# A change to a kernel

A Trainium2 kernel in Tile. Each change is traced through the code before it is run; then its result is given, and at the end why.

## The inputs

From the reference program:

~~~python
D_MODEL = 1024
BATCH = 1
SEQ = 2048
DEPTH = 1
GRID_W = 64
CTX_LEN = 256
HG_DK = 128
HG_HEADS = (D_MODEL // 2) // HG_DK
HG_DV = (D_MODEL // 2) // HG_HEADS
HG_WIDTH = HG_HEADS * HG_DV
RET_HEADS = 4
RET_DK = (D_MODEL // 2) // RET_HEADS
RET_DV = RET_DK
RET_WIDTH = RET_HEADS * RET_DV
MIX_WIDTH = HG_WIDTH + RET_WIDTH
CHUNK = 64
D_FF = ((8 * D_MODEL // 3 + 127) // 128) * 128
CONV_W = 3
ROPE_THETA = 10000.0
EPS = 1e-6
IN_SIZES = (HG_HEADS * HG_DK, HG_WIDTH, HG_HEADS * HG_DK, HG_HEADS * HG_DK, HG_WIDTH,
            RET_HEADS * RET_DK, RET_HEADS * RET_DK, RET_WIDTH, RET_WIDTH)
IN_WIDTH = sum(IN_SIZES)
IN_OFFSETS = tuple(sum(IN_SIZES[:i + 1]) for i in range(len(IN_SIZES) - 1))
kernel_name = 'hymba_hgrn2_retention_convffn_dit_block'
_drawn_inputs = setup_inputs
def setup_inputs(seed: int = 0) -> dict:
    key = jax.random.key(seed)
    ks = jax.random.split(key, 19)
    f32 = jnp.float32
    def nrm(k, shape, s):
        return jax.random.normal(k, shape, f32) * s
    x = nrm(ks[0], (BATCH, SEQ, D_MODEL), 1.0)
    c = nrm(ks[1], (BATCH, D_MODEL), 1.0)
    ctx = nrm(ks[2], (BATCH, CTX_LEN, D_MODEL), 1.0)
    c_ctx = nrm(ks[3], (D_MODEL,), 1.0)
    w_mod = nrm(ks[4], (DEPTH, D_MODEL, 6 * D_MODEL), 0.5 * D_MODEL ** -0.5)
    b_mod = nrm(ks[5], (DEPTH, 6 * D_MODEL), 0.02)
    norm1_g = 1.0 + nrm(ks[6], (DEPTH, D_MODEL), 0.02)
    w_in = nrm(ks[7], (DEPTH, D_MODEL, IN_WIDTH), D_MODEL ** -0.5)
    hgrn_lb = nrm(ks[8], (2, DEPTH + 1, HG_HEADS * HG_DK), 0.1)
    hgrn_norm_g = 1.0 + nrm(ks[9], (DEPTH, HG_WIDTH), 0.02)
    base = jnp.log(2.0 ** (5.0 + jnp.arange(RET_HEADS, dtype=f32)) - 1.0)
    ret_decay = base + nrm(ks[10], (DEPTH, 2, RET_HEADS), 0.01)
    ret_norm_g = 1.0 + nrm(ks[11], (DEPTH, RET_WIDTH), 0.02)
    w_out = nrm(ks[12], (DEPTH, MIX_WIDTH, D_MODEL), MIX_WIDTH ** -0.5)
    norm2_g = 1.0 + nrm(ks[13], (DEPTH, D_MODEL), 0.02)
    w_up = nrm(ks[14], (DEPTH, D_MODEL, 2 * D_FF), D_MODEL ** -0.5)
    conv_w = nrm(ks[15], (DEPTH, CONV_W, D_FF), CONV_W ** -0.5)
    conv_b = nrm(ks[16], (DEPTH, D_FF), 0.01)
    w_down = nrm(ks[17], (DEPTH, D_FF, D_MODEL), D_FF ** -0.5)
    final_g = 1.0 + nrm(ks[18], (D_MODEL,), 0.02)
    return {'x': x, 'c': c, 'ctx': ctx, 'c_ctx': c_ctx, 'w_mod': w_mod, 'b_mod': b_mod,
            'norm1_g': norm1_g, 'w_in': w_in, 'hgrn_lb': hgrn_lb, 'hgrn_norm_g': hgrn_norm_g,
            'ret_decay': ret_decay, 'ret_norm_g': ret_norm_g, 'w_out': w_out, 'norm2_g': norm2_g,
            'w_up': w_up, 'conv_w': conv_w, 'conv_b': conv_b, 'w_down': w_down, 'final_g': final_g}
def setup_inputs(seed=0):
    import zlib
    import numpy as np
    out = dict(_drawn_inputs(seed))
    spreads = {}
    factors = {'ctx': 3.39,
     'c_ctx': 3.307,
     'norm1_g': 5.401,
     'hgrn_lb': 3.385,
     'hgrn_norm_g': 8.0,
     'ret_norm_g': 8.0,
     'norm2_g': 8.0,
     'conv_b': 8.0,
     'final_g': 2.899}
    for name, (base, spread) in spreads.items():
        noise = np.random.default_rng([zlib.crc32(name.encode()), seed]).standard_normal(out[name].shape)
        drawn = base * np.exp(spread * noise) if base else spread * noise
        out[name] = __import__('jax').numpy.asarray(drawn.astype(out[name].dtype))
    for name, factor in factors.items():
        out[name] = (out[name] * factor).astype(out[name].dtype)
    return out
~~~

## The kernel

This version passes the check below. Parts that the changes do not touch are left out, as marked.

~~~python
from contextlib import ExitStack
from itertools import chain
import numpy as np
import concourse.bass as bass
import concourse.tile as tile
from concourse import mybir
F32 = mybir.dt.float32
F16 = mybir.dt.float16
BF16 = mybir.dt.bfloat16
I32 = mybir.dt.int32
U8 = mybir.dt.uint8
AF = mybir.ActivationFunctionType
ALU = mybir.AluOpType
PSUM = bass.MemoryType.PSUM
P = 128
SEQ = 2048
D = 1024
KT = D // P
G = 512
NG = SEQ // G
CT = 256
# ... lines 22 to 31 left out
V_N1, V_N2, V_LB, V_HN, V_RN, V_BM = 0, 8, 16, 32, 36, 40
NV = 88
KEPT = ("K0", "K1", "Q0", "Q1", "FG", "KTt", "ou0")
BANKS = dict(pj=3, sc=2, tu=3)
BUFS = dict(z=14, vg=7, q=4, wr=2, xs=3, Kl=KL, A=2, gate=NG + 1)
# ... lines 37 to 39 left out
ORDER = 4, 0, 1, 2, 3, 5, 6, 7
def view(t, off, dims):
    return bass.AP(t.tensor, t.offset + off, [t.ap[0]] + dims)
class Kern:
    def __init__(self, ctx, tc, I, out, dbg=None):
        self.ctx, self.tc, self.nc, self.I, self.out = ctx, tc, tc.nc, I, out
# ... lines 46 to 62 left out
        return self.psum.tile(shape, F32, tag=tag, bufs=BANKS[tag], name=name)
# ... lines 64 to 86 left out
    def allmax(self, col, tag="tu"):
# ... lines 88 to 92 left out
        self.nc.tensor.matmul(o, view(self.ones[0:1], 0, [[0, P]]), m, start=True, stop=True, skip_group_check=True)
        return o
    def setup(self):
        nc, tc, ctx, I = self.nc, self.tc, self.ctx, self.I
        self.psum = ctx.enter_context(tc.tile_pool(name="psum", bufs=1, space=PSUM))
        self.cp = cp = ctx.enter_context(tc.tile_pool(name="const", bufs=1))
        self.wp = ctx.enter_context(tc.tile_pool(name="weights", bufs=1))
        self.kp = ctx.enter_context(tc.tile_pool(name="kept", bufs=1))
        dp = ctx.enter_context(tc.tile_pool(name="dram", bufs=1, space=bass.MemoryType.DRAM))
        self.mixd = [dp.tile([P, SEQ], F32, name=f"mixd{k}") for k in range(KT)]
        self.x1d = [dp.tile([P, D], F32, name=f"x1d{i}") for i in range(SEQ // P)]
# ... lines 104 to 106 left out
        self.mp = self.mixctx.enter_context(tc.tile_pool(name="mix", bufs=1))
        self.ep = ep = self.mixctx.enter_context(tc.tile_pool(name="early", bufs=1, side="right"))
# ... lines 109 to 117 left out
        self.onesq = view(self.ones, 0, [[0, P]])
        self.dqx = cp.tile([P, 2], F32, name="dqx")
        self.xx = cp.tile([P, 1], F32, name="xx")
        self.sv = cp.tile([P, NV], F32, name="sv")
        self.cw = cp.tile([P, 4 * NF], F32, name="cw")
        self.modT = cp.tile([P, 2, 48], F32, name="modT")
# ... lines 124 to 126 left out
        self.silc = ep.tile([P, KT], F32, name="silc")
# ... lines 128 to 131 left out
        sc = mp.tile([2 * KT, P], F32, tag="Kl", bufs=KL, name="s_c")
# ... lines 133 to 137 left out
        self.W0, self.items0 = self.head_weights(ORDER[0], True)
        self.mod_loads()
        s2 = mp.tile([NV, P], F32, tag="Kl", bufs=KL, name="s2")
        for v, n, src in ((V_BM, 48, I["b_mod"].rearrange("o (a p) -> (o a) p", p=P)),
                          (V_N1, 8, I["norm1_g"].rearrange("o (a p) -> (o a) p", p=P)),
                          (V_LB, 16, I["hgrn_lb"].rearrange("d l (a p) -> (d l a) p", p=P)),
# ... lines 144 to 149 left out
        q.dma_start(s1[3 * NF:], I["conv_b"].rearrange("o (a p) -> (o a) p", p=P))
        p0 = self.ps("tu", [P, P], "p0")
        nc.tensor.transpose(p0[:, :16], sc, self.ident[:16, :16])
        cc = p0[:, :16].rearrange("p (d k) -> p k d", d=2)
        si = self.silb[:, :, :2]
        nc.scalar.activation(si, cc, AF.Sigmoid)
        nc.vector.tensor_tensor(si, si, cc, ALU.mult)
        nc.vector.tensor_copy(self.silc, self.silb[:, :, 0])
        nc.vector.tensor_reduce(self.sel, view(self.ident, 0, [[1, 2], [B, P // B]]), mybir.AxisListType.X, ALU.add)
        self.smalls = s2, s1
        self.ret_consts()
    def small_vectors(self):
        nc = self.nc
        s2, s1 = self.smalls
        p2 = self.ps("tu", [P, P], "p2")
        nc.tensor.transpose(p2[:, :NV], s2, self.ident[:NV, :NV])
        nc.vector.tensor_copy(self.sv[:, :NV], p2[:, :NV])
        p1 = self.ps("tu", [P, P], "p1")
        nc.tensor.transpose(p1[:, :4 * NF], s1, self.ident[:4 * NF, :4 * NF])
        nc.vector.tensor_copy(self.cw, p1[:, :4 * NF])
        mf = self.mp.tile([P, 5 * B], F32, tag="Kl", bufs=KL, name="mf")
        nc.gpsimd.dma_start(mf, self.I["masks"])
        nc.vector.tensor_copy(self.masks, mf)
    def lower_bounds(self):
        nc = self.nc
        a = view(self.sv, V_LB, [[8, 2], [1, 4]])
        b = view(self.sv, V_LB + 4, [[8, 2], [1, 4]])
        tmp = self.mp.tile([P, 24], F32, tag="Tb", bufs=1, name="tmp")
        m = tmp[:, 0:8].rearrange("p (d h) -> p d h", d=2)
        e = tmp[:, 8:24].rearrange("p (s d h) -> p s d h", s=2, d=2)
        nc.vector.tensor_tensor(m, a, b, ALU.max)
        nc.vector.tensor_tensor(e[:, 0], a, m, ALU.subtract)
        nc.vector.tensor_tensor(e[:, 1], b, m, ALU.subtract)
        nc.scalar.activation(e, e, AF.Exp)
        nc.vector.tensor_tensor(m, e[:, 0], e[:, 1], ALU.add)
# ... lines 185 to 191 stand in the diff
            nc.scalar.copy(rs, rows)
            rows = rs
        ps = self.ps("tu", [P, 4, 2], "modt_ps")
        for j in range(4):
# ... lines 196 to 202 stand in the diff
        wsrc = self.I["w_mod"][0].rearrange("(k p) n -> p k n", p=P)
        self.wm = []
        for j4, places in ((2, ("hx",) * 4), (3, ("hx",) * 4), (0, KEPT[:4]), (1, ("FG", "KTt", "ou0", "ou1"))):
            for k, tag in zip(range(0, KT, 2), places):
                w = self.slot_tile([P, 2, 512], F32, tag, "wm")
                nc.sync.dma_start(w, wsrc[:, k:k + 2, 512 * j4:512 * j4 + 512])
                self.wm += [(j4, k + i, w[:, i]) for i in range(2)]
            if j4 == 3:
                place = [h.rearrange("p k a t -> p (k a t)").bitcast(F32) for h in self.hc]
                place.append(self.slot_tile([P, G], F32, "qs", "x3"))
                self.x3 = self.load_rows(NG - 1, place)
            if j4 == 3:
                self.items0[0][0]()
    def mod_first(self):
        nc = self.nc
        for j4, k, w in self.wm:
            if k == 0:
                ps = self.ps("sc", [P, 512], "mod_ps")
            q = k % 4 * B
            nc.tensor.matmul(ps[q:q + B], self.silb[:, k], w, start=k < 4, stop=k >= 4, skip_group_check=True)
            if k == KT - 1:
# ... lines 224 to 241 stand in the diff
                    if k0 + kk == 0:
                        ins = nc.vector.tensor_scalar(acc, w[kk], c, None, ALU.mult)
# ... lines 244 to 250 stand in the diff
        for comp in self.loaded:
            comp()
        now, self.todo = self.todo[:n], self.todo[n:]
        for load, _ in now:
            if load:
                load()
        self.loaded = [c for _, c in now]
    def slot_tile(self, shape, dt, tag, name):
        if tag == "hx":
            return self.ep.tile(shape, dt, tag=tag, bufs=RING, name=name)
        pool = self.wp if tag in ("z", "vg", "q", "wr") else self.kp if tag in KEPT else self.fp if tag[0] in "xy" else self.mp
        return pool.tile(shape, dt, tag=tag, bufs=BUFS.get(tag, 1), name=name)
    def modulation(self, cpool, pool, gain, sc, sh, dqcol, room=1.0):
        nc = self.nc
        n = gain.shape[-1]
        shp = list(sc.shape)
        A = cpool.tile(shp, F32, name=f"A{dqcol}")
        B = cpool.tile(shp, F32, name=f"B{dqcol}")
        U = pool.tile(shp, F32, tag="ra", bufs=4, name="modu")
        nc.vector.tensor_scalar(U, sc, 1.0, None, ALU.add)
        nc.vector.tensor_tensor(U, U, gain, ALU.mult)
        j = pool.tile(shp, F32, tag="ra", bufs=4, name="modj")
        q = pool.tile([P, 2], F32, tag="wdq", bufs=4, name="modq")
        ax = mybir.AxisListType.XY if len(shp) == 3 else mybir.AxisListType.X
        for i, (v, n) in enumerate(((U, 2.0 * D), (sh, 2.0))):
            nc.vector.scalar_tensor_tensor(j, v, n * room ** 2, v, ALU.mult, ALU.mult)
            nc.vector.tensor_reduce(q[:, i:i + 1], j, ax, ALU.add)
        if dqcol:
            sb = pool.tile([P, 1], F32, tag="edge", bufs=2, name="sumb")
            nc.vector.tensor_copy(sb, self.allsum(q[:, 1:2]))
            nc.vector.tensor_tensor(self.xx, self.allmax(q[:, 0:1]), sb, ALU.add)
            nc.vector.tensor_scalar(self.xx, self.xx, 1.03 / room ** 2, None, ALU.mult)
        nc.vector.tensor_tensor(q[:, 0:1], q[:, 0:1], q[:, 1:2], ALU.add)
        s, i = self.pow2(self.wp, self.allmax(q[:, 0:1]), 1, "w")
        nc.vector.tensor_copy(self.dqx[:, dqcol:dqcol + 1], i)
# ... lines 286 to 296 left out
    def norm_rows(self, g, xn):
# ... lines 298 to 310 left out
        r = self.rstd(self.mp, ssq[:, :nt], nt, D)
# ... lines 312 to 323 left out
    def first_blocks(self, g, xn, places, bank, early=0):
# ... lines 325 to 339 left out
        for k in range(4):
            for r in range(2):
                kk = k + 4 * r
                tp = self.transposed(xn, kk, bank)
                f = places[2 * k + r]()[:, :2 * n]
# ... lines 345 to 375 left out
    def places(self, tags, name, parts=1):
# ... lines 377 to 386 left out
    def with_blocks(self, proj, blocks):
        for j in range(14):
            next(proj)
            if 0 < j < 6 or j > 7:
                next(blocks, None)
# ... lines 392 to 421 left out
    def unit(self, mm, shape, banks, temps, evac, lin=(None, None), first=False):
# ... lines 423 to 457 left out
        def kept(o, ps, f):
# ... lines 459 to 465 left out
        kept(s0, pa, 0)
# ... lines 467 to 472 left out
        kept(su, pa, 1)
# ... lines 474 to 476 left out
        kept(s6, pc, 1)
# ... lines 478 to 557 left out
    def head_weights(self, h, first=False):
# ... lines 559 to 568 left out
        for nm, tag, cols in want:
            raws, st = [], {}
            def load(cols=cols, raws=raws, tag="wr"):
                for c in cols:
                    raws.append(self.slot_tile([P, KT, P], F32, tag, "raw"))
                    nc.sync.dma_start(raws[-1], src[:, :, c:c + P])
            def start(nm=nm, tag=tag, raws=raws, st=st):
                n = len(raws)
                w = [self.slot_tile([P, 2, 4, P], F16, tag, "w_" + nm) for _ in range(7 if n == 2 else 2)]
# ... lines 578 to 584 left out
                if n == 2:
                    st["steps"] = self.pair_blocks(raws, w, s, neg)
                    next(st["steps"])
# ... lines 588 to 592 left out
            def more(st=st):
                next(st["steps"], None)
                next(st["steps"], None)
            items.append((load, start))
# ... lines 597 to 602 left out
    def decay_gates(self, FG, X, h, n, W):
        nc = self.nc
        w, dq = W["z"]
        def evac(d, half, c, s):
            nc.scalar.activation(FG[:, d, half * n // 2:(half + 1) * n // 2], self.whole(c, s), AF.Sigmoid, scale=dq)
        yield from self.head_unit(*self.fm(w, X, n // 2), evac)
        for d in range(2):
            nc.vector.tensor_scalar(FG[:, d, :n], FG[:, d, :n], self.omlb[:, d, h:h + 1], self.lb[:, d, h:h + 1],
# ... lines 611 to 615 left out
    def hg_context(self, pool, h, W, st):
        nc = self.nc
        n = CT
        FG = self.slot_tile([P, 2 * 2 * CT], F32, "KTt", "cFG")
        T = FG[:, :2 * n].rearrange("p (d t) -> p d t", d=2)
# ... lines 621 to 624 left out
        V = pool.tile([P, 2, P], F32, tag="Kl", bufs=KL, name="cV")
# ... lines 626 to 628 left out
        for lv in LEVELS:
            nb = n // (2 * lv)
            for d, ko, to in ((0, 0, 1), (1, lv, 0)):
                kv = view(KK, d * n + ko, [[2 * lv, nb], [1, lv]])
                tv = view(T, d * (n // lv) + to, [[2, nb], [0, lv]])
                nc.vector.tensor_tensor(kv, kv, tv, ALU.mult)
            T = self.totals(T, Tc if lv == 64 else FG[:, o:o + n // lv].rearrange("p (d t) -> p d t", d=2))
# ... lines 636 to 660 left out
    def hg_proj(self, pool, h, g, W, pr, cur):
        nc = self.nc
        X = self.features(h, g)
        FG = self.slot_tile([P, 2, G], F32, "FG", "FG")
        yield from self.decay_gates(FG, X, h, G, W)
# ... lines 666 to 668 left out
        K, Q = self.kq_tiles()
        nc.vector.tensor_scalar(K, FG, -1.0, 1.0, ALU.mult, ALU.add)
        for d in range(2):
            nc.vector.tensor_tensor(Q[:, d], qs, FG[:, 1 - d], ALU.mult)
        ks = pool.tile([P, G], F32, tag="Kl", bufs=KL, name="ks")
        nc.gpsimd.tensor_tensor(ks, K[:, 0], K[:, 1], ALU.add)
        V = pool.tile([P, 4, P], F32, tag="V", bufs=2, name="V")
# ... lines 676 to 684 left out
        pr.update(FG=FG, K=K, Q=Q, qs=qs, ks=ks, V=V, gate=gate)
    def hg_sweep1(self, pool, h, g, slot, pr, st):
        nc = self.nc
        FG, K, Q, qs, ks, V, gate = (pr[n] for n in ("FG", "K", "Q", "qs", "ks", "V", "gate"))
# ... lines 689 to 691 left out
        sc = self.ps("sc", [P, 4, B], "sd")
# ... lines 693 to 696 left out
        T = FG
        T128 = pool.tile([P, 2, 4], F32, tag=f"T128_{slot}", bufs=1, name="T128")
        for li, lv in enumerate(LEVELS):
            nb = G // (2 * lv)
            near = 2 * lv <= B
            if near:
                Kl = pool.tile([P, G], F32, tag="Kl", bufs=KL, name="Kl")
                nc.scalar.copy(Kl.rearrange("p (b two i) -> p b two i", two=2, i=lv), view(K, 0, [[2 * lv, nb], [G + lv, 2], [1, lv]]))
                sc = self.ps("sc", [P, 4, B], "sc")
                for c, js, o in blocks:
                    qv = view(Q, o, [[2 * lv, B // (2 * lv)], [G + lv, 2], [1, lv]])
                    nc.tensor.matmul(sc[js, c], Kl[:, o:o + B], qv, start=True, stop=True, skip_group_check=True)
            else:
                sc = self.ps("sc", [P, 4, lv], "sf")
# ... lines 711 to 715 left out
            kv = view(K, 0, [[G + lv, 2], [2 * lv, nb], [1, lv]])
            nc.vector.tensor_tensor(kv, kv, view(T, 1, [[G // lv - 1, 2], [2, nb], [0, lv]]), ALU.mult)
# ... lines 718 to 720 left out
            qv = view(Q, 0, [[G + lv, 2], [2 * lv, nb], [1, lv]])
            nc.vector.tensor_tensor(qv, qv, view(Tl, G // lv + 1, [[-G // lv - 1, 2], [2, nb], [0, lv]]), ALU.mult)
            if near:
                nc.vector.copy_predicated(Ad, view(self.masks, li * B, [[0, 4], [1, B]]), sc)
            else:
                for j in range(P // lv):
                    nc.scalar.copy(A[j * lv:(j + 1) * lv, :, (j ^ 1) * lv:((j ^ 1) + 1) * lv], sc[j * lv:(j + 1) * lv])
                if lv == B:
                    for _, js, o in blocks[:P // B]:
# ... lines 730 to 749 left out
        op = self.ps("sc", [P, 4, P], "op")
# ... lines 751 to 796 left out
    def hg_sweep2b(self, pool, h, g, st, own):
        nc = self.nc
        r = st["grp"][g]
        nc.vector.tensor_tensor(r["op"], r["op"], view(r["rs"], 0, [[1, 4], [0, P]]), ALU.mult)
# ... lines 801 to 804 left out
    def weave(self, main, filler, n_main, n_fill):
        done = 0
        for j, _ in enumerate(main):
            while filler is not None and done * n_main < (j + 1) * n_fill:
                done += 1
                if next(filler, self) is self:
                    filler = None
        for _ in filler or ():
            pass
    def step(self, p, i, W, cur, prev, pr):
        pool = self.mp
        g = NG - 1 - i
        slot = i if p % 2 == 0 else NG - 1 - i
        last = p == 2 * NH
        h = None if last else ORDER[p]
        hg = not last and h < NH
        hp = ORDER[p - 1]
# ... lines 822 to 828 left out
        for j in range(3):
            next(main, None)
# ... lines 831 to 840 left out
    def heads(self):
        nc, pool = self.nc, self.mp
        W, items = self.W0, self.items0
        self.mod_first()
        place = [self.gate_tile() for _ in range(4)]
        xc = self.load_rows(None, place)
        self.norm_rows(NG - 1, self.x3)
        for _, comp in items[:4]:
            comp()
        items[4][0]()
        self.mod1 = self.modulation(self.ep, pool, view(self.sv, V_N1, [[0, 2], [1, 8]]), self.modT[:, :, 8:16],
                                    self.modT[:, :, 0:8], 0, 1.3)
        ftags = "Kl", "Kl", "qf0", "qf1", "K0", "Q0"
        for _ in self.first_blocks(NG - 1, self.x3, self.places(ftags, "ftmp"), "pj", 1):
            pass
        for _, comp in items[4:]:
            comp()
        for w, dq in W.values():
            nc.vector.tensor_tensor(dq, dq, self.dqx[:, 0:1], ALU.mult)
        prev, items = None, []
        cur = dict(grp={}, sg={})
        pr = {}
        first = self.ret_proj(pool, ORDER[0] % NH, NG - 1, W, pr, cur, True)
        zq = ("z",) * 7 + ("q",)
        rows = lambda g, tags: self.norm_rows(g, self.load_rows(g, [p() for p in self.places(tags, f"x{g}")]))
        x2 = rows(2, zq)
        for _ in self.with_blocks(first, self.first_blocks(2, x2, self.places(ftags, "ftmp"), "tu")):
            pass
        Wn = W
        for s in range(4 * 2 * NH):
            p, i = divmod(s, NG)
            pn, inn = divmod(s + 1, NG)
            hg = ORDER[p] < NH
            hn = ORDER[pn] if pn < 2 * NH else None
            if i == 0:
                if p < 2 * NH - 1:
# ... lines 877 to 883 stand in the diff
                        while pairs or mods:
                            items += (pairs.pop(0) if pairs else none) + (mods[:2] or none)
                            mods = mods[2:]
                        n = 4
                    self.todo += items
                else:
                    items = self.out_weights()
                    self.todo += items[:5]
                    n = 1
                self.n_tick = n
            if i == NG - 1:
                while self.todo or self.loaded:
                    self.tick(4)
                if p == 2 * NH - 1:
                    self.todo += items[5:]
            blocks = None
            if s == 0:
                for _ in self.first_blocks(None, self.norm_rows(None, xc), self.places(("A", "A", "Ta", "Kl"), "cftmp", 2), "tu"):
                    pass
                blocks = self.first_blocks(1, rows(1, ("ou1", "ou2", "ou3", "q", "qf2")), self.places(zq, "ftmp"), "pj")
            if s == 1:
                blocks = self.first_blocks(0, rows(0, ("ou2", "ou3", "qf2", "gate", "gate", "q")), self.places(zq, "ftmp"), "pj")
                self.lower_bounds()
            prn = {}
            nxt = cur if inn else dict(grp={}, sg={})
            if hn is not None:
                filler = (self.hg_proj if hn < NH else self.ret_proj)(pool, hn % NH, NG - 1 - inn, Wn if inn == 0 else W, prn, nxt, *((True,) if blocks else ()))
                if blocks:
                    filler = self.with_blocks(filler, blocks)
            else:
                filler = chain(self.ret_gate(NH - 1, 0, W, cur), self.ret_gate(NH - 1, 1, W, cur))
            n_fill = 8 if hn is None else 18 if hn < NH else 11 if hn == 2 * NH - 1 else 14
            self.weave(self.step(p, i, W, cur, prev, pr), filler, (14 if hg else 8) + (0 if i else 19 if hg else 10), n_fill)
            pr = prn
            if i == NG - 1:
                prev, W, cur = cur, Wn, nxt
        for i in range(NG):
            self.weave(self.step(2 * NH, i, None, None, prev, None), self.ret_gate(NH - 1, i + 2, W, prev) if i < 2 else None, 3, 4)
            if i == 1:
                self.mixed_pairs(0)
    def ret_loads(self):
        nc, I = self.nc, self.I
        q = nc.scalar
        self.rtmp = tmp = self.mp.tile([P, 44], F32, tag="Ta", bufs=1, name="tmp")
        self.ramp = self.mp.tile([P, 4, P], F32, tag="A", bufs=2, name="ramp")
        src = I["ret_decay"]
        q.dma_start(tmp[:, :8], bass.AP(src.tensor, src.offset, [[0, P], [1, 8]]))
        q.dma_start(tmp[:, 40:44], I["colr"])
        q.dma_start(self.ramp, I["ramp"])
    def ret_consts(self):
        nc, cp = self.nc, self.ep
        tmp, ramp = self.rtmp, self.ramp
        rd, lg, y, u, w = (tmp[:, 8 * j:8 * j + 8] for j in range(5))
        colr = tmp[:, 40:44]
        nc.vector.tensor_scalar(y, rd, -1.0, None, ALU.mult)
        nc.vector.tensor_tensor(y, y, rd, ALU.min)
        nc.scalar.activation(y, y, AF.Exp)
        nc.vector.tensor_scalar(u, y, 1.0, None, ALU.add)
        nc.scalar.activation(lg, u, AF.Ln)
        nc.vector.tensor_scalar(w, u, -1.0, None, ALU.add)
        nc.vector.tensor_tensor(w, y, w, ALU.subtract)
        nc.vector.reciprocal(u, u)
        nc.vector.tensor_tensor(w, w, u, ALU.mult)
        nc.vector.tensor_tensor(lg, lg, w, ALU.add)
        nc.vector.tensor_scalar(rd, rd, 0.0, None, ALU.min)
        nc.vector.tensor_tensor(lg, rd, lg, ALU.subtract)
        self.Dm = cp.tile([P, NH, P], F32, name="Dm")
        self.qd = cp.tile([P, 2, NH], F32, name="qd")
        self.kd = cp.tile([P, 2, NH], F32, name="kd")
        self.cd = cp.tile([P, 2, NH], F32, name="cd")
        nc.scalar.activation(self.cd, lg.rearrange("p (d h) -> p d h", d=2), AF.Exp, scale=float(P))
        e = self.mp.tile([P, 2, P], F32, tag="A", bufs=2, name="re")
        for h in range(NH):
            for d in range(2):
# ... lines 958 to 1003 left out
    def ret_proj(self, pool, h, g, W, pr, cur, first=False):
# ... lines 1005 to 1020 left out
        V = pool.tile([P, 4, P], F32, tag="V", bufs=2, name="rV")
# ... lines 1022 to 1037 left out
        nc.gpsimd.tensor_tensor(pt, pt, view(sin, 0, [[0, 2], [1, G]]), ALU.mult)
        with self.tc.issue_after(self.last.ins):
            nc.vector.tensor_tensor(qk, qk, view(cos, 0, [[0, 2], [1, G]]), ALU.mult)
        nc.vector.tensor_tensor(qk, qk, pt, ALU.add)
        pr.update(qk=qk, V=V)
    def ret_sweep1(self, pool, h, g, slot, pr, st):
        nc = self.nc
        qk, V = pr["qk"], pr["V"]
        sc = self.ps("sc", [P, 4, P], "rsc")
# ... lines 1047 to 1050 left out
        nc.vector.tensor_tensor(A, sc, view(self.Dm, h * P, [[0, 4], [1, P]]), ALU.mult)
# ... lines 1052 to 1059 left out
        op = self.ps("sc", [P, 4, P], "rop")
# ... lines 1061 to 1065 left out
        ob = self.ps("sc", [P, 4, P], "rob")
# ... lines 1067 to 1075 left out
        st["grp"][g] = dict(qf=qf, Uf=Uf, T128=view(self.cd, h, [[NH, 2], [0, 4]]), op=opart)
# ... lines 1077 to 1092 left out
    def broadcast_cols(self, dtile, dst, j0):
        nc = self.nc
        for half in range(2):
            ps = self.ps("tu", [P, 4, P], "bc")
            for j in range(4):
                d = dtile(j)
                nc.vector.tensor_scalar(d, self.ident, self.modT[:, 0, j0 + 4 * half + j:j0 + 4 * half + j + 1], None, ALU.mult)
                nc.tensor.matmul(ps[:, j], view(self.ones, 0, [[0, P]]), d, start=True, stop=True, skip_group_check=True)
            nc.scalar.copy(dst[:, half * 512:half * 512 + 512], ps.rearrange("p j t -> p (j t)"))
    def out_weights(self):
        nc, I = self.nc, self.I
# ... lines 1104 to 1106 left out
        gain = lambda k: self.sv[:, V_HN + k:V_HN + k + 1]
        raws = {}
        def item(k):
            def load():
                raws[k] = self.wp.tile([P, D], F32, tag="wr", bufs=WR, name="wor")
                nc.sync.dma_start(raws[k], I["w_out"][0, k * P:(k + 1) * P])
            def comp():
                if k == 0:
                    self.g1b = self.slot_tile([P, D], F32, "FG", "g1b")
                    dg = self.mp.tile([P, 2, P], F32, tag="Tb", bufs=1, name="diag")
                    self.broadcast_cols(lambda j: dg[:, j % 2], self.g1b, 16)
# ... lines 1118 to 1131 left out
            return load, comp
        return [item(k) for k in range(KT)]
    def mixed_pairs(self, g):
        nc, pool = self.nc, self.kp
        q = pool.tile([P, 1], F32, tag="edge", bufs=2, name="q1")
# ... lines 1137 to 1139 left out
        mm = pool.tile([P, 2], F32, tag="tap", bufs=2, name="mm")
# ... lines 1141 to 1155 left out
        for k0 in range(0, KT, 2):
            f = self.wp.tile([P, 2, G], F32, tag="wr", bufs=WR, name="mxf")
            for kk in range(2):
                k = k0 + kk
# ... lines 1160 to 1163 left out
    def x1_tiles(self, g):
        o = []
        for t in (("FG", "KTt", "ou0", "y6"), ("y11", "y12"), ("y13", "K0", "K1"), ("Q0", "Q1", "FG", "KTt"))[g]:
            n = 2 if t in ("y11", "y12", "y13") else 1
            w = self.slot_tile([P, n, D], F32, t, "x1")
            o += [w[:, i] for i in range(n)]
        return o
    def out_product(self, g):
        nc, I, wo = self.nc, self.I, self.wo
        mp, io = self.mixp[g]
        x1 = self.x1_tiles(g)
        for i in range(4):
# ... lines 1176 to 1188 left out
            nc.vector.tensor_scalar(xi, xi, self.rstd(self.kp, ssq[:, 0:1], 1, D), None, ALU.mult)
        return [(x[:, :512], x[:, 512:]) for x in x1]
    def modulated(self, f, k, xn):
        A2, B2, _ = self.mod2
# ... lines 1193 to 1201 left out
        self.held = [X[m].rearrange("p k a t -> p k (a t)").bitcast(F32) for m in (5, 3)]
# ... lines 1203 to 1208 left out
    def second_norm_b(self, t, xb):
# ... lines 1210 to 1215 left out
        for k in range(4):
            if t == 0:
                f = self.slot_tile([P, 2, G], F32, ("ou0", "FG", "KTt")[k % 3], "ftmp")
                b12, b22 = f[:, 0], f[:, 1]
            else:
                b12, b22 = (self.slot_tile([P, G], F32, "q", "ftmp") for _ in range(2))
# ... lines 1222 to 1226 left out
            pair(X[2][:, k], b22, nc.gpsimd)
            pair(X[4][:, k], b11, nc.vector)
            sub(b12, b22, b12)
            pair(X[6][:, k], b12, nc.gpsimd)
            sub(b22, b22, b11)
            sub(b12, b22, b21)
            pair(X[5][:, k], b22, nc.vector)
            pair(X[3][:, k], b12, nc.vector)
            yield
    def out_proj(self):
        self.mod2 = self.modulation(self.cp, self.kp, self.sv[:, V_N2:V_N2 + 8], self.modT[:, 0, 32:40],
                                    self.modT[:, 0, 24:32], 1, 4.0)
        self.feats = [None, None]
        x0 = self.out_product(0)
        self.mixed_pairs(1)
        self.mixed_pairs(2)
        self.second_norm_a(0, x0)
        x1 = self.out_product(1)
        self.mixed_pairs(3)
        for _ in self.second_norm_b(0, x1):
            pass
        x2 = self.out_product(2)
        self.ffn_setup()
        self.bg = [self.up_weights(0, 0)]
        self.work(99)
        self.second_norm_a(1, x2)
        x3 = self.out_product(3)
        self.bg = [self.second_norm_b(1, x3)]
    def work(self, n):
        while n and self.bg:
            if next(self.bg[0], self) is self:
                self.bg.pop(0)
            else:
                n -= 1
    def ffn_setup(self):
# ... lines 1262 to 1267 stand in the diff
        nc.vector.scalar_tensor_tensor(t, w, -1.0, w, ALU.mult, ALU.max)
        nc.vector.tensor_tensor(self.a2, t[:, :NF], t[:, NF:2 * NF], ALU.add)
        nc.vector.tensor_tensor(self.a2, self.a2, t[:, 2 * NF:], ALU.add)
        nc.vector.tensor_tensor(self.a2, self.a2, self.a2, ALU.mult)
        nc.vector.tensor_scalar(self.a2, self.a2, self.xx, 2.0, ALU.mult, ALU.mult)
        c = self.cw[:, 3 * NF:]
        nc.vector.scalar_tensor_tensor(self.c2, c, 2.0, c, ALU.mult, ALU.mult)
        m = self.modT[:, 1]
        self.sas, self.ias = m[:, :NJ], m[:, NJ:2 * NJ]
        self.wq = m[:, 2 * NJ:4 * NJ], self.sv[:, :2 * NJ]
        self.W = {}
        self.rows = {}
    def up_weights(self, j, ty):
        nc, kp = self.nc, self.kp
        wup = self.I["w_up"][0].rearrange("(k p) n -> p k n", p=P)
        raw = []
        for f in (j, j + NJ):
            r = self.slot_tile([P, KT, P], F32, "wr", "wur")
            nc.sync.dma_start(r, wup[:, :, ty * FF + f * P:ty * FF + (f + 1) * P])
            raw.append(r)
        yield
        W = [self.slot_tile([P, 2, 4, P], F16, "z", "w7") for _ in range(7)]
        ssq = kp.tile([P, 2], F32, tag="ssqw2", bufs=2, name="ssqw")
        sqs = [W[5 + i].rearrange("p a k n -> p (a k n)").bitcast(BF16) for i in range(2)]
        for i in range(2):
            nc.scalar.activation(sqs[i], raw[i].rearrange("p k n -> p (k n)"), AF.Square, scale=4.0, accum_out=ssq[:, i:i + 1])
        yield
        col = self.ps("sc", [P, 2], "col")
        for i in range(2):
            for k in range(KT):
                nc.tensor.matmul(col[:, i:i + 1], sqs[i][:, k * P:(k + 1) * P], self.onesb, start=k == 0 and i == 0,
                                 stop=k == KT - 1 and i == 1, skip_group_check=True)
        s, neg, dq = self.scales(self.allsum(ssq, "sc"), self.dqx[:, 1:2], ("dqz", "dqvg")[ty])
        if ty == 0:
            tap = kp.tile([P, 2, 3], F32, tag="taps", bufs=2, name="taps")
            nc.vector.tensor_scalar(tap, view(self.cw, j, [[NJ, 2], [NF, 3]]), dq, None, ALU.mult)
            row = kp.tile([P, 2], F32, tag="row", bufs=2, name="row")
            nc.vector.scalar_tensor_tensor(row, col, 1.0 / 16, view(self.a2, j, [[NJ, 2]]), ALU.mult, ALU.mult)
            nc.vector.tensor_tensor(row, row, view(self.c2, j, [[NJ, 2]]), ALU.add)
            self.rows[j] = row
            self.W[j, 0] = W, tap
        else:
            row = self.rows.pop(j)
# ... lines 1311 to 1343 left out
    def ffn_unit(self, W, X, evac, odd):
        if odd:
            u, t4 = (self.slot_tile([P, G], F32, "q", "ta") for _ in range(2))
        else:
            ta = self.slot_tile([P, 2, G], F32, "ou0", "ta")
            u, t4 = ta[:, 0], ta[:, 1]
        tb = self.slot_tile([P, G], F32, "xs", "tb")
        mm, shape = self.fm(W, X, G)
        return self.unit(mm, shape, ("pj", "tu"), (u, t4, tb), evac)
    def gate_evac(self, j, t, act, ends):
        nc = self.nc
        tap = self.W[j, 0][1]
        stt = nc.vector.scalar_tensor_tensor
        def evac(f, half, c, s):
# ... lines 1358 to 1365 left out
                ends[f][4] = self.kp.tile([P, 4, 2], F32, tag=f"edge{f}", bufs=2, name="edge")
            edge = ends[f][4]
            nc.scalar.copy(edge[:, n], view(c, 0, [[G - 1, 2]]))
# ... lines 1369 to 1398 left out
    def ahead(self, steps):
        next(steps)
        yield
    def ffn_up(self):
        U = self.up_weights(0, 1)
        self.bg.append(self.ahead(U))
        for j in range(NJ):
# ... lines 1406 to 1409 left out
            for ty in range(2):
                if j + 1 < NJ and ty:
                    self.bg.append(U)
                    U = self.up_weights(j + 1, 1)
                    self.bg.append(self.ahead(U))
                for t in range(2):
                    evac = self.gate_evac(j, t, act, ends) if ty == 0 else self.up_evac(j, t, act)
                    for _ in self.ffn_unit(self.W[j, ty][0], self.feats[t], evac, t):
                        self.work(2)
                    if ty == 0 and t == 0:
                        self.bg += [self.ahead(U)] * (j + 1 < NJ) + [self.down_blocks(j)]
                    if ty == 1:
                        self.bg.append(self.act_pairs(j, t, act[t]))
                if ty == 0:
                    self.work(99)
        self.work(99)
    def down_weights(self, m, n):
        nc = self.nc
        src = self.I["w_down"][0].rearrange("(j p) n -> p j n", p=P)
        tags = (("y0", "y1", "y2"), ("y10", "y11", "y12"))[n % 2]
        W = [self.slot_tile([P, 4, 2, G], F16, tag, "wd") for tag in tags]
        for c, w in enumerate(W):
            j0 = 4 * c
            nj = min(4, NJ - j0)
            b = self.slot_tile([P, 4, G], F32, ("y6", "y13")[c % 2], "wdr")
            if m < 3:
                r, h = ((0, 0), (1, 0), (1, 1))[m]
                nc.sync.dma_start(b[:, :nj], src[:, NJ * r + j0:NJ * r + j0 + nj, h * G:h * G + G])
            else:
                nc.sync.dma_start(b[:, :nj], self.wdd[m][:, j0:j0 + nj])
            for i in range(nj):
                r = self.rj[:, j0 + i:j0 + i + 1]
                nc.scalar.activation(w[:, i, 0], b[:, i], AF.Copy, scale=r)
                nc.vector.scalar_tensor_tensor(w[:, i, 1], b[:, i], r, w[:, i, 0], ALU.mult, ALU.subtract)
                if i % 2:
# ... lines 1445 to 1450 stand in the diff
        for c, tag in enumerate((("y3", "y4", "y5"), ("y7", "y8", "y9"))[n % 2]):
            nj = min(4, NJ - 4 * c)
            x = self.slot_tile([P, 4, 2, G], F16, tag, "actl")
            self.nc.sync.dma_start(x[:, :nj], src[:, 4 * c:4 * c + nj])
            X.append(x)
        return lambda j, q, i: X[j // 4][:, j % 4, q, i * P:i * P + P]
    def ffn_down(self):
        nc, I, kp = self.nc, self.I, self.kp
        q = kp.tile([P, 1], F32, tag="neg", bufs=2, name="qd")
        nc.vector.tensor_tensor(self.wq[0], self.wq[0], self.wq[1], ALU.add)
        nc.vector.tensor_reduce(q, self.wq[0], mybir.AxisListType.X, ALU.max)
        nc.vector.tensor_scalar(q, q, 16.5, None, ALU.mult)
        sd, idn = self.pow2(kp, self.allmax(q, "sc"), 1, "d")
        ndn = kp.tile([P, 1], F32, tag="neg", bufs=2, name="ndn")
        nc.vector.tensor_scalar(ndn, idn, -1.0, None, ALU.mult)
        self.rj = self.ias
        nc.vector.tensor_scalar(self.rj, self.ias, sd, None, ALU.mult)
# ... lines 1468 to 1474 stand in the diff
        def place(a, t, half):
            o = []
            while len(o) < 4:
                tag = halves.pop(0)
                if tag[0] in "KQ":
                    w = self.slot_tile([P, 2, G], F32, tag, "c")
                    o += [w[:, 0], w[:, 1]]
                else:
                    o.append(self.slot_tile([P, G], F32, tag, "c"))
            for i in range(4):
                C[a, t, i, half] = o[i]
        stt = nc.vector.scalar_tensor_tensor
        ssqs = {}
        fs = self.cw[:, :32].rearrange("p (i h) -> p i h", h=2)
        def residual(a, t, i, half):
            c = C[a, t, i, half]
            row = (4 * (2 * t + (a == "B")) + i) * P
            hs = slice(half * G, half * G + G)
            x = self.slot_tile([P, G], F32, "xs", "x1l")
            nc.sync.dma_start(x, self.x1d[row // P][:, hs])
            nc.vector.tensor_tensor(c, c, gb[:, hs], ALU.mult)
            nc.vector.tensor_tensor(c, c, x, ALU.add)
            return c, x, row
        def finish(a, t, i, half, pd=None):
            if pd is None:
                c, x, row = residual(a, t, i, half)
            else:
                c, row = C[a, t, i, half], (4 * (2 * t + (a == "B")) + i) * P
                x = self.slot_tile([P, G], F32, "xs", "x1l")
                nc.vector.tensor_tensor(x, pd, gb[:, :G], ALU.mult)
                nc.vector.tensor_tensor(c, c, x, ALU.add)
            if half:
                ssqs[a, t, i] = fs[:, len(ssqs)]
            ssq = ssqs[a, t, i]
            nc.scalar.activation(x, c, AF.Square, accum_out=ssq[:, half:half + 1])
            if not half:
                nc.gpsimd.tensor_tensor(ssq[:, 0:1], ssq[:, 0:1], ssq[:, 1:2], ALU.add)
                r = self.rstd(kp, ssq[:, 0:1], 1, D)
                for half in (1, 0):
# ... lines 1514 to 1519 stand in the diff
            x = nxt
            if s + 1 < len(loads):
                nxt = self.act_load(loads[s + 1][1], loads[s + 1][2], s + 1)
            if t == 0 and n + 1 < len(order):
                self.bg.append(self.down_weights(order[n + 1], n + 1))
            if m in (0, 5):
                place("A", t, int(m == 5))
            elif m in (6, 4):
                place("B", t, int(m == 4))
            w = self.W[m]
            for i in range(4):
                pd = self.ps(("pj", "tu")[i % 2], [P, G], "pd")
                for j in range(NJ):
                    self.mm3(pd, lambda q: x(j, q, i), lambda q: w(j, q), j == 0, j == NJ - 1)
                A = lambda half: C["A", t, i, half]
                B = lambda half: C["B", t, i, half]
                if m == 0:
                    nc.scalar.activation(A(0), pd, AF.Copy, scale=idn)
                elif m == 5:
                    stt(A(1), pd, idn, A(0), ALU.mult, ALU.add)
                elif m == 1:
                    finish("A", t, i, 0, pd)
                elif m == 2:
                    stt(A(1), pd, idn, A(1), ALU.mult, ALU.add)
                    finish("A", t, i, 1)
                    residual("A", t, i, 0)
                elif m == 6:
                    stt(B(0), pd, idn, A(1), ALU.mult, ALU.add)
                elif m == 4:
                    stt(B(1), pd, idn, B(0), ALU.mult, ALU.add)
                    stt(A(1), pd, idn, A(1), ALU.mult, ALU.add)
                    finish("B", t, i, 1)
                else:
# ... lines 1553 to 1561 stand in the diff
                self.work(99)
                if m == 2:
                    nc.vector.tensor_scalar(gb[:, :G], gb[:, :G], idn, None, ALU.mult)
    def run(self):
        nc, tc, ctx = self.nc, self.tc, self.ctx
        self.setup()
        self.heads()
        self.mixctx.close()
        self.fp = ctx.enter_context(tc.tile_pool(name="feats", bufs=1, side="right"))
        self.out_proj()
        self.ffn_up()
        self.ffn_down()
def _consts():
    s = np.arange(P)
    masks = []
    for h in LEVELS:
        same = (s[:, None] // (2 * h)) == (s[None, :] // (2 * h))
        m = (same & ((s[:, None] // h) != (s[None, :] // h))).astype(np.float32)
        if 2 * h <= B:
            masks.append(np.concatenate([m[j:j + B, j:j + B] for j in range(0, P, B)], 0))
    masks = np.concatenate(masks, 1)
    f = s.astype(np.float32)
    ramp = np.zeros((P, 4, P), np.float32)
    rel = f[None, :] - f[:, None]
    ramp[:, 0], ramp[:, 1] = np.maximum(rel, 0), np.maximum(-rel, 0)
    ramp[:, 2], ramp[:, 3] = rel >= 0, rel <= 0
    colr = np.stack([P - 1 - f, f, f + 1, P - f], 1).astype(np.float32)
    fr = (np.float32(10000.0) ** (-np.arange(32, dtype=np.float32) / np.float32(32))).astype(np.float32)
    pos = np.arange(64, dtype=np.float32)
    ang = (fr[s % 32][:, None] * pos[None, :]).astype(np.float32)
    sign = np.where((s % 64) < 32, -1.0, 1.0).astype(np.float32)
    tok = np.arange(SEQ)
    at = np.where((s < 64)[:, None], ang[:, tok // 64], ang[:, tok % 64])
    rope = np.stack([np.cos(at), np.sin(at) * sign[:, None]], 1).astype(np.float32)
    return dict(ident=np.eye(P, dtype=np.float32), masks=masks, ramp=ramp, colr=colr, rope=rope)
_INS = ['x', 'c', 'ctx', 'c_ctx', 'w_mod', 'b_mod', 'norm1_g', 'w_in', 'hgrn_lb', 'hgrn_norm_g', 'ret_decay',
        'ret_norm_g', 'w_out', 'norm2_g', 'w_up', 'conv_w', 'conv_b', 'w_down', 'final_g']
def kernel(**inputs):
# ... lines 1600 to 1602 left out
    arrays, I = {}, {}
# ... lines 1604 to 1607 left out
        I[name] = nc.dram_tensor(f"in_{name}_dram", a.shape, mybir.dt.from_np(a.dtype), kind="ExternalInput").ap()
    out = nc.dram_tensor("out_0_dram", (1, SEQ, D), F32, kind="ExternalOutput").ap()
# ... lines 1610 to 1613 left out
~~~

## The check

Each version is built for the chip and then run in the instruction-level simulator with its race detector on. The run must end, and the outputs must be finite and agree with the reference within bounds. A version can fail by a data race, a semaphore race, a deadlock, NaN or inf, wrong values, a read of memory that it has not written, or a refusal by the build. The simulator fills memory that was never written with NaN and refuses most reads of bytes that still belong to an earlier tile. Tile gives a tile its slot at its first write; tiles of one tag take their slots in the order in which the code first writes them, while other ready work may be reordered; a deadlock over slots is found when the kernel is built.

## Change 1, to the kernel above

~~~diff
--- before.py
+++ after.py
@@ -185,7 +185,7 @@
         nc.vector.reciprocal(m, m)
         nc.vector.tensor_tensor(self.lb, e[:, 0], m, ALU.mult)
         nc.vector.tensor_scalar(self.omlb, self.lb, -1.0, 1.0, ALU.mult, ALU.add)
-    def mod_rows(self, rows, nr, j4):
+    def mod_rows(self, rows, nr, j4, kept=False):
         nc = self.nc
         if nr == 2:
             rs = self.mp.tile([P, 512], F32, tag="Kl", bufs=KL, name="modrow")
@@ -196,7 +196,7 @@
             sel = self.sel if nr == 2 else self.ones
             nc.tensor.matmul(ps[:, j, :nr], rows[:, j * P:(j + 1) * P], sel, start=True, stop=True, skip_group_check=True)
         o = self.modT[:, :nr, 4 * j4:4 * j4 + 4].rearrange("p d j -> p j d")
-        bm = view(self.sv, V_BM + 4 * j4, [[1, 4], [0, nr]])
+        bm = o if kept else view(self.sv, V_BM + 4 * j4, [[1, 4], [0, nr]])
         nc.vector.tensor_tensor(o, ps[:, :, :nr], bm, ALU.add)
     def mod_loads(self):
         nc = self.nc
@@ -224,18 +224,22 @@
                 if j4 == 2:
                     self.small_vectors()
                 self.mod_rows(ps, 2, j4)
-    def mod_later(self, j4):
+    def mod_later(self, j4, places=("q", "FG"), kept=False):
         nc = self.nc
         wsrc = self.I["w_mod"][0].rearrange("(k p) n -> p k n", p=P)
         st = {}
         def item(k0):
             def load():
-                st[k0] = w = [self.slot_tile([P, 512], F32, "q", "wm") for _ in range(2)]
+                if places[0] == "wr":
+                    wr = self.slot_tile([P, 2, 512], F32, "wr", "wm")
+                    st[k0] = w = [wr[:, i] for i in range(2)]
+                else:
+                    st[k0] = w = [self.slot_tile([P, 512], F32, places[0], "wm") for _ in range(2)]
                 for kk in range(2):
                     nc.sync.dma_start(w[kk], wsrc[:, k0 + kk, 512 * j4:512 * j4 + 512])
             def comp():
                 if k0 == 0:
-                    st["acc"] = self.slot_tile([P, 512], F32, "FG", "macc")
+                    st["acc"] = self.slot_tile([P, 512], F32, places[1], "macc")
                 acc, w = st["acc"], st[k0]
                 for kk in range(2):
                     c = self.silc[:, k0 + kk:k0 + kk + 1]
@@ -244,7 +248,7 @@
                     else:
                         ins = nc.vector.scalar_tensor_tensor(acc, w[kk], c, acc, ALU.mult, ALU.add)
                 if k0 + 2 == KT:
-                    self.mod_rows(acc, 1, j4)
+                    self.mod_rows(acc, 1, j4, kept)
             return load, comp
         return [item(k0) for k0 in range(0, KT, 2)]
     def tick(self, n=2):
@@ -877,7 +881,7 @@
                     Wn, items = self.head_weights(ORDER[p + 1])
                     n = -(-len(items) // 6)
                     if ORDER[p] in (5, 6):
-                        mods = [it for c in ((4, 5, 6, 7), (8, 9, 10, 11))[ORDER[p] - 5] for it in self.mod_later(c)]
+                        mods = [it for c in ((4, 5, 6), (7, 8, 9))[ORDER[p] - 5] for it in self.mod_later(c)]
                         pairs = [items[k:k + 2] for k in range(0, len(items), 2)]
                         none = [(None, lambda: None)] * 2
                         items = []
@@ -1262,6 +1266,7 @@
         nc, cp = self.nc, self.cp
         self.onesb = cp.tile([P, 1], BF16, name="onesb")
         nc.vector.tensor_copy(self.onesb, self.ones)
+        nc.vector.tensor_copy(self.modT[:, 0, 40:48], self.sv[:, V_BM + 40:V_BM + 48])
         self.a2, self.c2 = (self.sv[:, V_BM + i * NF:V_BM + (i + 1) * NF] for i in range(2))
         t = self.slot_tile([P, 3 * NF], F32, "FG", "tabs")
         w = self.cw[:, :3 * NF]
@@ -1445,6 +1450,21 @@
                     yield
         yield
         self.W[m] = lambda j, q: W[j // 4][:, j % 4, q]
+    def gates_later(self):
+        for j4 in (10, 11):
+            ahead = None
+            for load, comp in self.mod_later(j4, ("wr", "ou0"), True):
+                load()
+                yield
+                if ahead:
+                    ahead()
+                    yield
+                ahead = comp
+            ahead()
+            yield
+        dg = self.slot_tile([P, 2, P], F32, "xs", "diag")
+        self.broadcast_cols(lambda j: dg[:, j % 2], self.gb, 40)
+        yield
     def act_load(self, m, t, n):
         src = self.actd[m][t]
         X = []
@@ -1468,7 +1488,7 @@
         order = (0, 5, 6, 4, 3, 2, 1)
         self.bg.append(self.down_weights(order[0], 0))
         self.work(99)
-        gb = self.slot_tile([P, D], F32, "FG", "gb")
+        gb = self.gb = self.slot_tile([P, D], F32, "FG", "gb")
         fgb = self.slot_tile([P, D], F32, "KTt", "fgb")
         halves = ["z"] * 14 + ["q"] * 4 + ["vg"] * 7 + ["K0", "K1", "Q0", "Q1"]
         C = {}
@@ -1514,6 +1534,7 @@
                     c, hs = C[a, t, i, half], slice(half * G, half * G + G)
                     stt(c, c, r, fgb[:, hs], ALU.mult, ALU.mult)
                     nc.sync.dma_start(self.out[0, row:row + P, hs], c)
+        late = self.gates_later()
         loads = [(n, m, t) for n, m in enumerate(order) for t in range(2)]
         nxt = self.act_load(order[0], 0, 0)
         for s, (n, m, t) in enumerate(loads):
@@ -1553,9 +1574,9 @@
                     stt(B(0), pd, ndn, B(0), ALU.mult, ALU.add)
                     finish("B", t, i, 0)
                 self.work(1)
+                if n < 3:
+                    next(late, None)
             if m == 0 and t == 0:
-                dg = self.slot_tile([P, 2, P], F32, "xs", "diag")
-                self.broadcast_cols(lambda j: dg[:, j % 2], gb, 40)
                 fg = I["final_g"]
                 nc.sync.dma_start(fgb, bass.AP(fg.tensor, fg.offset, [[0, P], [1, D]]))
             if t == 1:
~~~

### Trace

**Step 1. The hunks in order.**
- `mod_rows` gains `kept`. If set, the bias operand is `o`, a slice of `modT`, instead of the `V_BM` columns of `sv`.
- `mod_later` gains `places` and `kept`. With `"wr"`, one [P, 2, 512] F32 tile serves as the two weight rows. The accumulator tag becomes `places[1]`.
- `heads`: the deferred lists shrink from (4..7), (8..11) to (4, 5, 6), (7, 8, 9).
- `ffn_setup` copies `sv[:, 80:88]` into `modT[:, 0, 40:48]`.
- New `gates_later`: j4 = 10 and 11 through `wr` and `ou0`, then `broadcast_cols` into `self.gb` with a diagonal in `xs` and banks of tag `tu`.
- `ffn_down`: `gb` is also stored as `self.gb`, `late` is created, and `next(late, None)` runs after each `i` while n < 3. The old broadcast after m == 0, t == 0 goes.

**Step 2. Do the columns that leave `heads` have readers before `ffn_down`?** j4 = 10, 11 fill columns 40..47. `out_weights` broadcasts from column 16 (j4 = 4, 5), and `out_proj` reads 32:40 and 24:32 (j4 = 6..9). Head 5 now gives 3 × 4 = 12 items, head 6 gives 12. The `while self.todo or self.loaded` loop drains them at `i == NG - 1`. The only printed reader of 40..47 is the gate broadcast, so nothing earlier loses its value.

**Step 3. Does the bias survive?** D_FF = 2816, so NF = 22 and, with the taps paired as j and j + NJ, NJ = 11. `self.a2` is `sv[:, 40:62]` and `self.c2` is `sv[:, 62:84]`; `c2` would destroy columns 80..83. The new copy precedes the first write of `c2` in program order and reads columns 80..83, which that write overlaps, so the tracked dependency orders the two. The reused row of `modT` is `self.modT[:, 1]`: `sas` 0..10, `ias` 11..21, `wq` 22..43. The copy goes to row 0, disjoint from all of these. The bias is intact at the late read.

**Step 4. `kept` addition.** For j4 = 10, `o` is [P, 4, 1] over columns 40..43, and `tensor_tensor(o, ps, o, add)` has one PSUM input and one SBUF input, with output equal to its input element for element. One PSUM tensor input is what VectorE permits. For j4 = 11 the columns are 44..47. Legal and right.

**Step 5. Slots of `wr`.** The tile is 2 × 512 × 4 = 4096 bytes, equal to `[P, KT, P]` F32, with 2 buffers. `gates_later` runs load 0, load 1, comp 0, load 2, comp 1, load 3, comp 2, comp 3. Load 2 waits for the readers of load 0, which are comp 0 and already emitted. j4 = 11 starts when comp 3 has been emitted. There is no circular wait here. Printed `down_weights` and `act_load` take only y tags, so they do not hold `wr`.

**Step 6. `ou0`, `xs` and `tu`.** `ou0` carried the `ffn_unit` temporaries, whose uses end with `ffn_up`; `halves` does not contain it, so the accumulator has a free slot. `diag` is 1 KiB in a 3-buffer `xs` tag whose other tiles are short lived. `modt_ps` and `bc` borrow `tu`, where `pd` for odd i is evacuated before `next(late, None)`. The semaphores are Tile's own. Nothing closes a cycle in these tags.

**Step 7. Is `gb` ready for its first reader?** Yields per j4: 1 after the first load, 2 for each of the next three items, 1 after the last comp, so 8. Two j4 make 16, and the broadcast runs in call 17. Calls occur for n = 0, 1, 2, two t, four i: 24. Call 17 is n = 2, t = 0, i = 0. With order (0, 5, 6, 4, 3, 2, 1), m = 0, 5, 6 never touch `gb`; the first reader is `finish("B", ...)` for m = 4, n = 3. The broadcast comes first, and the generator ends before n = 3. The scaling of `gb[:, :G]` after m == 2 stays later.

**Step 8. Who owns every operand of the moved comps?** Each comp reads `c = self.silc[:, k0 + kk:k0 + kk + 1]` as the per-partition scalar of `tensor_scalar` or `scalar_tensor_tensor`. That tile is created by `self.silc = ep.tile([P, KT], F32, name="silc")`, and `ep` is the pool "early", entered on `self.mixctx` with `side="right"`. The diff leaves that line alone.

`run` executes `self.heads()`, then `self.mixctx.close()`, then opens `self.fp`, the pool "feats", on the same `side="right"`. Before the change every `mod_later` comp ran inside `heads`, while "early" was open; the drain of step 2 guarantees that. Now eight comps, j4 = 10 and 11 with k0 = 0, 2, 4, 6, run in `ffn_down`, long after the close.

Could something rewrite `silc` or copy it to `cp`? The only printed write is `nc.vector.tensor_copy(self.silc, self.silb[:, :, 0])` in `setup`. `gates_later` calls `mod_later` unchanged in this respect, and no printed line rebinds the name. This does not close.

**Step 9. What lies at those bytes.** `slot_tile` sends tags starting with x or y to `self.fp`. "feats" grows from the same side that "early" occupied. It holds `y0`..`y13`, with three `[P, 4, 2, G]` F16 tiles of 8 KiB per partition per weight set, and `xs`. Its opening bytes reuse what "early" gave back. The 32-byte-per-partition `silc` was inside "early"; its exact offset depends on lines left out, but a pool this large reaches far into that region. The first late comp runs on the second `next(late)` past load 1, at n = 0, t = 0, i = 2 (call 3), when weights and activations already stand in the y tiles. The scalar is then feature, weight or activation data, read through a handle whose tile has been freed.

**Step 10. Other operands of the same comps.** `self.ones` is still used by the passing broadcast in `ffn_down`, as are `ident` and `modT` (made in `cp`). `sel` is taken only for nr == 2. Only `silc` belongs to a closed pool.

**Step 11. Weighing.** The bias save, column lists, slot rotation and call count all hold. The late read of `silc` after `self.mixctx.close()` is certain on every schedule. The simulator refuses reads of bytes held under another tile, so it should be met at the first late comp, before wrong gates reach the output. The less likely form is a build-time cycle, if the release of `silc` were made to wait for its late reader while "feats" waits for that release; the printed lines do not show this. The forecast is a read of memory that now holds another tile's data.

Verdict before the run: it reads memory that it has not written, or goes out of bounds (chance of passing: 4 in 100).

### Result

The version deadlocked.

~~~text
DeadlockException: Deadlock detected!
Tile mm_20625 (needed by I-20626, InstTensorReduce from kernel.py::1145) is waiting for a slot of tag 'tap' of pool 'kept' (bufs=2); all of that tag's slots are held by mm_20113, mm_20569.
Tile mxf_20598 (needed by I-20599, InstDMACopy from kernel.py::1164) is waiting for a slot of tag 'wr' of pool 'weights' (bufs=2); all of that tag's slots are held by mxf_20584, mxf_20591.
Tile q1_21012 (needed by I-21013, InstTensorReduce from kernel.py::1141) is waiting for a slot of tag 'edge' of pool 'kept' (bufs=2); all of that tag's slots are held by q1_20556, q1_20612.
Tile tp_20682 (needed by I-20683, InstMatmult from kernel.py::326) is waiting for a slot of tag 'sc' of pool 'psum' (bufs=2); all of that tag's slots are held by tp_20666, tp_20674.
If the tiles on a line above must be live at the same time, raise bufs= for their tag or give some of them another tag.
  line 1631, in kernel: with tile.TileContext(nc, schedule_with_timeline_sim=True) as tc, ExitStack() as ctx:
~~~

## Trying a fix

Step 8 names the fault: `silc`, in the closed pool "early", has readers in `ffn_down`. Step 11's release cycle likely withholds "feats" space, stalling `mm_20625`, `mxf_20598`, `q1_21012` and `tp_20682`. The scalars need a persistent home; spent columns `sv[:, 24:32]` cost no space.

~~~diff
--- before.py
+++ after.py
@@ -186,4 +186,7 @@
         nc.vector.tensor_tensor(self.lb, e[:, 0], m, ALU.mult)
         nc.vector.tensor_scalar(self.omlb, self.lb, -1.0, 1.0, ALU.mult, ALU.add)
+        kept = self.sv[:, V_LB + 8:V_LB + 16]
+        nc.vector.tensor_copy(kept, self.silc)
+        self.silc = kept
     def mod_rows(self, rows, nr, j4, kept=False):
         nc = self.nc
~~~

Every `mod_later` computation runs after `lower_bounds`, so none reads the early tile any more and its release no longer depends on `ffn_down`. Columns 24 to 31 have had their last printed use; `wq` stops at column 21, the gains begin at 32 and `a2` at 40. No space is added. The remaining risks are a left-out use of those columns and a second slot cycle among the late `wr`, `ou0` or `xs` tiles. Chance of passing: 84 in 100.

The patched version passed the check.

The messages name neither `silc` nor "feats"; the failing and the passing version differ only in where `silc` lies from `lower_bounds` on. The pass confirms that moving `silc` off "early" removes the deadlock; which "feats" tile took its bytes stays unshown, and the patched version was not run on a chip. The patch cures the fault for the check and keeps the late columns. "the gains begin at 32" is loose: `V_N1` and `V_N2` begin at 0 and 8, and `V_HN` at 32. A `cp` tile could serve, its space untested.

## Why change 1 failed

The deciding rule is that a tile's release depends on all its accessors, in whatever phase they are emitted. Closing the pool does not drop the later ones. Before the change, the last reader of `silc` came inside `heads`, so "feats" could take those bytes while `out_proj` and `ffn_up` ran. The moved readers stand behind that same work, which closes the cycle.

On a chip. The build stops while the instructions are being ordered, so no program exists and nothing reaches a chip.

The trace in hindsight. Step 8 found the right operand. Steps 9 and 11 then drew the wrong result. Step 9 says the scalar is read "through a handle whose tile has been freed", with the y tiles already in place. It assumed that closing the pool frees the bytes, whereas later tiles of "feats" wait for the late comps.

Step 11 named the right form, "if the release of `silc` were made to wait for its late reader", but ranked it less likely because "the printed lines do not show this". The order in `run`, taken with the release rule, points to it. Its late read "certain on every schedule" does not hold, since no schedule was completed.

Step 5's "no circular wait here" holds only for the rotation of `wr` within `gates_later`. In step 9 the first late comp does fall in call 3, but that is the first call past load 1 (call 2), not the second. The patched version passed with the rotation and call order of `gates_later` unchanged, and no second fault showed.

To carry over. When work moves past the close of a pool, list every operand of the moved instructions and the pool each comes from. Where one belongs to the closed pool and a later pool opens on the same side, follow its release to the last reader and look for a cycle through the later pool's tiles, rather than for stale bytes.
